# A change to a kernel

A Trainium2 kernel in Tile for eight cores. Each change is traced through the code before it is run; then its result is given, and at the end why.

## The inputs

From the reference program:

~~~python
D_MODEL = 1024
BATCH = 1
SEQ = 1024
DEPTH = 2
MIX_W = 256
N_BRANCH = 4
GM_CHUNK = 128
GM_GROUPS = 4
GM_GD = MIX_W // GM_GROUPS
ATT_HEADS = 4
ATT_HD = MIX_W // ATT_HEADS
DIL_PATTERNS = ((128, 1), (512, 4), (2048, 16))
ATT_BLOCK = 64
REL_BUCKETS = 32
REL_MAX_DIST = 1024
ML_HEADS = 4
ML_HD = MIX_W // ML_HEADS
ML_CHUNK = 64
ML_CONV = 3
POOL_WINDOWS = (2, 4, 8, 16)
POOL_GD = MIX_W // len(POOL_WINDOWS)
N_EXPERTS = 16
EXPERT_FF = 1024
EC_FACTOR = 2
DEEPNORM_ALPHA = (2 * DEPTH) ** 0.25
DEEPNORM_BETA = (8 * DEPTH) ** -0.25
LN_EPS = 1e-5
IN_SIZES = (MIX_W, MIX_W,
            3 * MIX_W,
            4 * MIX_W,
            2 * ML_HEADS, 2 * ML_HEADS,
            MIX_W,
            N_BRANCH * D_MODEL)
N_IN = 10 * MIX_W + 4 * ML_HEADS + N_BRANCH * D_MODEL
kernel_name = 'hybrid_gated_mixers_ec_moe_encoder'
_first_inputs = setup_float32
_narrow_inputs = setup_float32
~~~

The reference program's inputs, by name, type and shape, before any split over the cores:

~~~text
x: bfloat16 [1, 1024, 1024]
w_in: bfloat16 [2, 1024, 6672]
b_in: bfloat16 [2, 6672]
gm_ln_g: bfloat16 [2, 256]
gm_ws: bfloat16 [2, 4, 128, 128]
gm_bs: bfloat16 [2, 4, 128]
rel_bias: bfloat16 [32, 4]
ml_conv: bfloat16 [2, 3, 512]
ml_fbias: bfloat16 [2, 2, 4]
ml_norm_g: bfloat16 [2, 256]
pool_w: bfloat16 [2, 4, 64, 64]
pool_scale: bfloat16 [2, 256]
w_branch: bfloat16 [2, 4, 256, 1024]
w_out: bfloat16 [2, 1024, 1024]
ln1_g: bfloat16 [2, 1024]
ln1_b: bfloat16 [2, 1024]
w_router: bfloat16 [2, 1024, 16]
w_e1: bfloat16 [2, 16, 1024, 1024]
w_e3: bfloat16 [2, 16, 1024, 1024]
w_e2: bfloat16 [2, 16, 1024, 1024]
ln2_g: bfloat16 [2, 1024]
ln2_b: bfloat16 [2, 1024]
~~~

## The kernel

This version passes the check below. Parts that the changes do not touch are left out, as marked.

~~~python
import contextlib
import math
import numpy as np
import concourse.bass as bass
from concourse import mybir
from concourse.bass import ds
DBG = None
bf = mybir.dt.bfloat16
f32 = mybir.dt.float32
i32 = mybir.dt.int32
A = mybir.AluOpType
F = mybir.ActivationFunctionType
AX = mybir.AxisListType
G8 = [list(range(8))]
# ... lines 15 to 25 left out
def _bucket_consts():
# ... lines 27 to 34 left out
    mult = (n <= 64).astype(np.float64) + ((d % 4 == 0) & (n <= 256)) + ((d % 16 == 0) & (n <= 1023))
# ... lines 36 to 38 left out
C_SF = 0
C_SB = 4
# ... lines 41 to 46 left out
NCC = 44
def _core_consts():
    cc = np.zeros((8, 128, NCC), np.float32)
    bm = np.zeros((8, 128, 4, 128), np.float32)
    bh = np.zeros((8, 16, 4, 128), np.float32)
    for c in range(8):
# ... lines 53 to 66 left out
        for R in range(8):
            cc[c, :, C_R + R] = 128.0 * R
        for g, w in enumerate((2, 4, 8, 16)):
            for tp in range(128):
                pos = c * 128 + tp
                lo, hi = max(pos - w // 2, 0), min(pos + w // 2, 1024)
                for t in range(lo, hi):
# ... lines 74 to 77 left out
                    elif loc < 0:
                        bh[c, loc + 8, g, tp] += v
                    else:
                        bh[c, 8 + loc - 128, g, tp] += v
                bm[c, tp, g, tp] -= 1.0
    return cc, bm, bh
def kernel(tc, ins, outs):
    nc = tc.nc
    V, S, T, P, SP = nc.vector, nc.scalar, nc.tensor, nc.gpsimd, nc.sync
    def npbf(a):
        import ml_dtypes
        return np.ascontiguousarray(a).astype(ml_dtypes.bfloat16)
    oh, lm = _bucket_consts()
# ... lines 91 to 112 stand in the diff
    ch = pid // 4
    def dbg(name, ap):
        if DBG is None or name not in DBG:
            return
        t = nc.dram_tensor("dbg_" + name, list(ap.shape), ap.dtype)
        P.dma_start(out=t[:], in_=ap)
    def after(inst, dep):
        if dep is not None:
            tc.add_manual_dep(inst.ins, dep.ins.name, mybir.DependencyInfo(mybir.DependencyClass.Sync, mybir.DependencyReason.DATA), reason="prefetch order")
        return inst
    es = contextlib.ExitStack()
    with es:
        cst = es.enter_context(tc.sbuf_pool(name="cst", bufs=1))
# ... lines 126 to 128 left out
        ex = es.enter_context(tc.sbuf_pool(name="ex", bufs=2))
        sm = es.enter_context(tc.sbuf_pool(name="sm", bufs=2))
        psw = es.enter_context(tc.psum_pool(name="psw", bufs=2))
        pss = es.enter_context(tc.psum_pool(name="pss", bufs=4))
        dr = es.enter_context(tc.tile_pool(name="dr", bufs=1, space=bass.MemoryType.DRAM))
        def pw(dt=f32, n=1024):
            return psw.tile([128, n], dt, name="pw")
# ... lines 136 to 142 stand in the diff
            SP.dma_start(out=xn[:, r0:r1, :], in_=ins["x"][0, r0 * 128:r1 * 128, :].rearrange("(r p) d -> p r d", p=128))
        br = cst.tile([128, 1232], bf, name="br")
        P.memset(br[:], 0.0)
        plw = cst.tile([128, 2, 128], bf, name="plw")
        P.memset(plw[:], 0.0)
        ones = cst.tile([128, 512], bf, name="ones")
        V.memset(ones[:], 1.0)
        ifz = cst.tile([128, 2, 2, 16], f32, name="ifz")
        P.memset(ifz[:], 0.0)
        sh = cst.tile([1, 2, 8], f32, name="sh")
        P.memset(sh[:], 0.0)
        msk = cst.tile([1, 2, 8], f32, name="msk")
# ... lines 155 to 174 left out
        def load_bias_nat(l, Q):
# ... lines 176 to 181 left out
            Q.dma_start(out=fb[:], in_=ins["ml_fbias"][l].rearrange("a b -> (a b)").unsqueeze(0))
            P.tensor_tensor(br[0:1, 1224:1232], br[0:1, 1224:1232], fb[:], A.add)
        def load_bias_cols(l, Q):
            bi = ins["b_in"][l]
            bv = bi[512:2304].rearrange("(i c) -> c i", c=256)
            bc = wp.tile([128, 6], bf, name="bc")
            Q.dma_start(out=bc[0:64, 0:2], in_=bv[ds(hd * 64, 64), 0:2], allow_slow_non_contiguous=True)
            Q.dma_start(out=bc[64:128, 0:2], in_=bv[ds(hd * 64, 64), 3:5], allow_slow_non_contiguous=True)
            Q.dma_start(out=bc[:, 2:6], in_=bi[ds(pid * 512 + 2576, 512)].rearrange("(c p) -> p c", p=128), allow_slow_non_contiguous=True)
            bcf = wp.tile([128, 6], f32, name="bcf")
            P.tensor_copy(bcf[:, 0:2], bc[:, 0:2])
            P.tensor_scalar(bcf[:, 2:6], bc[:, 2:6], 0.5, None, A.mult)
# ... lines 194 to 205 stand in the diff
            Q.dma_start(out=gbs[:], in_=ins["gm_bs"][l].rearrange("g p -> p g"), allow_slow_non_contiguous=True)
            glg = wp.tile([128, 256], bf, name="glg")
            Q.dma_start(out=glg[:], in_=ins["gm_ln_g"][l].partition_broadcast(128))
            mng = wp.tile([128, 64], bf, name="mng")
            Q.dma_start(out=mng[:], in_=ins["ml_norm_g"][l, ds(hd * 64, 64)].partition_broadcast(128))
            for b in range(2):
                o = b * 64
                Q.dma_start(out=plw[o:o + 64, :, o:o + 64], in_=ins["pool_w"][l].rearrange("(a b) p q -> b p a q", b=2)[b])
            pls = wp.tile([128, 2], bf, name="pls")
            Q.dma_start(out=pls[:], in_=ins["pool_scale"][l].rearrange("(a p) -> p a", p=128), allow_slow_non_contiguous=True)
            plsf = wp.tile([128, 2], f32, name="plsf")
# ... lines 217 to 223 stand in the diff
            for j, n in enumerate(("ln%d_g" % i, "ln%d_b" % i)):
                after(SP.dma_start(out=t[:, j, :], in_=ins[n][l].partition_broadcast(128)), dep)
            return t
        def load_wad(l):
            t = we.tile([128, 8, 1024], bf, name="wbig")
            SP.dma_start(out=t[:, :, 0:512], in_=wi_of(l)[:, :, 0:512])
            SP.dma_start(out=t[:, :, 512:768], in_=wi_of(l)[:, :, 2320:2576])
            return t
        def load_wg(l, t):
            SP.dma_start(out=t[:, :, 464:976], in_=wi_of(l)[:, :, ds(pid * 512 + 2576, 512)])
        def load_wbr(l, dep=None):
            t = we.tile([128, 8, 1024], bf, name="wbig")
            wb = ins["w_branch"][l]
            after(SP.dma_start(out=t[:, 0:2, :], in_=wb[0].rearrange("(a p) d -> p a d", p=128)), dep)
            after(SP.dma_start(out=t[0:64, 2:6, :], in_=wb[1].rearrange("(a p) d -> p a d", p=64)), dep)
            after(SP.dma_start(out=t[64:128, 2:6, :], in_=wb[2].rearrange("(a p) d -> p a d", p=64)), dep)
            after(SP.dma_start(out=t[:, 6:8, :], in_=wb[3].rearrange("(a p) d -> p a d", p=128)), dep)
            return t
        def load_big(src, dep=None):
            t = we.tile([128, 8, 1024], bf, name="wbig")
            src = src.rearrange("(k p) d -> p k d", p=128)
            for z in range(4):
# ... lines 246 to 295 stand in the diff
            W["wo"] = load_big(ins["w_out"][0])
            W["e", 0, 1] = load_big(ins["w_e1"][0, 0])
        def rstd_of(mv, n, eps=EPS):
            r = sm.tile([128, n], f32, name="rstd")
            V.tensor_scalar(r[:], mv, eps, None, A.add)
            P.tensor_tensor(r[:], r[:], mhalf[:].to_broadcast([128, n]), A.pow)
            return r
        def residual_ln(z_src, g, b, outb, scale=1.0):
            st = sm.tile([128, 2, 6], f32, name="st")
            for z in range(2):
                zs = slice(z * 512, (z + 1) * 512)
                V.scalar_tensor_tensor(xres[:, zs], xres[:, zs], ALPHA * scale, z_src[z], A.mult, A.add)
# ... lines 308 to 311 left out
            for z in range(2):
                zs = slice(z * 512, (z + 1) * 512)
                V.scalar_tensor_tensor(xres[:, zs], xres[:, zs], mv[:, 0:1], g[:, zs], A.subtract, A.mult)
            for z in range(2):
                zs = slice(z * 512, (z + 1) * 512)
                V.scalar_tensor_tensor(outb[:, zs], xres[:, zs], r[:, 0:1], b[:, zs], A.mult, A.add)
            def finish():
                V.scalar_tensor_tensor(xres[:], xres[:], r[:, 0:1], b, A.mult, A.add)
            return finish
        def transpose_block(src, dst):
            pt = p1((128, 8, 128), bf)
            for k in range(8):
# ... lines 324 to 329 stand in the diff
            xo = act.tile([128, 8, 128], bf, name="xo")
            xT = act.tile([128, 8, 8, 128], bf, name="xT")
            if l == 0:
                for R in range(8):
                    pt = p1((128, 8, 128), bf)
                    for k in range(8):
                        T.transpose(pt[:, k, :], xn[:, R, k * 128:(k + 1) * 128], ident)
                    if R % 2:
                        S.copy(xT[:, R, :, :], pt[:])
                    else:
                        V.tensor_copy(xT[:, R, :, :], pt[:])
                V.tensor_copy(xo[:], xT[:, ds(pid, 1), :, :].rearrange("p a k t -> p (a k) t"))
            else:
                transpose_block(xb, xo)
                with tc.collective(replica_groups=G8, shared_outs=[xT[:]], sems=1) as cc_:
                    inc = cc_.remote_dma_broadcast_einops(
                        xT[:].rearrange("p r k t -> p r (k t)"), xo[:].rearrange("p k t -> p (k t)"),
                        remote_sem=cc_.sems[0], repeat="R p f -> S p R f")
                    cc_.wait_inc(cc_.sems[0], inc, acquire=[xT[:]])
# ... lines 349 to 371 left out
                V.scalar_tensor_tensor(at[:, 0:256], av[:, 256:512], mv[:, 0:1], W["glg"][:], A.subtract, A.mult)
# ... lines 373 to 381 left out
                    V.scalar_tensor_tensor(ya[:, sl], pm[:, sl], W["gbs"][:, g:g + 1], av[:, sl], A.add, A.mult)
# ... lines 383 to 388 left out
            def branch_d():
# ... lines 390 to 394 left out
                pd = p1((128, 2, 256))
# ... lines 396 to 413 left out
                S.copy(po[0:64, :, :], pp[0:64, :, :])
                S.copy(po[64:128, :, :], pp2[64:128, :, :])
                yield
                pm = p1((128, 2, 128))
                for j in range(2):
                    T.matmul(pm[:, j, :], plw[:, j, :], po[:, j, :], start=True, stop=True)
                for j in range(2):
                    S.mul(yT[:, 2 + j, :], pm[:, j, :], W["pls"][:, j:j + 1])
                yield
            ba = branch_a()
            bd = branch_d()
# ... lines 425 to 432 stand in the diff
                pn = p1((128, 2, 256))
                for z in range(2):
                    R = bp * 2 + z
                    for k in range(8):
                        T.matmul(pn[:, z, 0:208], xT[:, R, k, :], W["wm"][:, k, 256:464], start=(k == 0), stop=False)
                    first_mm = T.matmul(pn[:, z, 0:208], ones[:, 0:128], br[:, 1024:1232], start=False, stop=True)
                V.tensor_copy(ifn[:, bp * 2:bp * 2 + 2, :], pn[:, :, 192:208])
                rp = (fh * 4 + bp * 2) if bp < 2 else (bp * 2 - fh * 4)
                V.tensor_copy(v2[:, ds(rp, 2), :, 0:64], pn[:, :, 0:128].rearrange("p a (b c) -> p a b c", b=2))
                S.activation(oth[:, bp * 2:bp * 2 + 2, :], pn[:, :, 128:192], F.Tanh, scale=0.5)
# ... lines 443 to 447 left out
            acol = act.tile([128, 12], f32, name="acol")
            flo = act.tile([128, 2, 4], f32, name="flo")
            nMb = act.tile([128, 2, 512], f32, name="nMb", tag="C4")
            def chain():
# ... lines 452 to 501 left out
                V.tensor_scalar(acol[:], pcol[:, 0:12], -1.0, None, A.mult)
                S.activation(flo[:].rearrange("p a b -> p (a b)"), pcol[:, 12:20], F.Exp)
                for d_ in range(2):
                    pb2 = p1()
                    gx, c0 = ((gst, C_SF), (gsr, C_SB))[d_]
                    for i in range(4):
                        T.matmul(pb2[:, i * 128:(i + 1) * 128], ccs[0:16, c0 + i:c0 + i + 1].to_broadcast([16, 128]), gx[:, 1, :], start=True, stop=True)
                    S.copy(nMb[:, d_, :], pb2[:])
# ... lines 510 to 530 stand in the diff
                    V.tensor_scalar(dg[64:128, j * 3 + t_, :], ident[64:128, 64:128], W["cw"][64:128, j, t_:t_ + 1], None, A.mult)
            cth = act.tile([128, 1024], bf, name="cth", tag="F2")
            def proj(j):
                pq = pw()
# ... lines 535 to 546 stand in the diff
                    for t_ in range(3):
                        T.matmul(pc[64:128, z * 512:(z + 1) * 512], dg[64:128, j * 3 + t_, :], craw[64:128, j, z * 512 + t_:z * 512 + t_ + 512], start=(t_ == 0), stop=(t_ == 2))
                S.activation(cth[64:128, :], pc[64:128, :], F.Tanh, scale=0.5)
                own, othr = ds(fh * 512, 512), ds(512 - fh * 512, 512)
                if j == 0:
                    V.scalar_tensor_tensor(qBC[64:128, :], cth[64:128, own], 1.0, pc[64:128, own], A.add, A.mult)
                else:
                    V.scalar_tensor_tensor(kBC[64:128, 0:512], cth[64:128, own], 1.0, pc[64:128, own], A.add, A.mult)
                    V.scalar_tensor_tensor(kBC[64:128, 512:1024], cth[64:128, othr], 1.0, pc[64:128, othr], A.add, A.mult)
            ybc = act.tile([128, 4, 128], bf, name="ybc")
            pes, pTs = {}, {}
            def b_logits(i):
                ps = pw()
# ... lines 560 to 568 left out
            def b_trans(i):
                pt = p1((128, 8, 128), bf)
                for k in range(8):
                    T.transpose(pt[:, k, :], pes[i][:, k * 128:(k + 1) * 128], exch)
                pT = sm.tile([128, 8, 128], bf, name="pT")
                V.tensor_copy(pT[:, 0:4, :], pt[:, 0:4, :])
                S.copy(pT[:, 4:8, :], pt[:, 4:8, :])
                pTs[i] = pT
            def b_pv(i):
                for k in range(8):
# ... lines 579 to 641 stand in the diff
                    olo, ohi = (j + 1, 4) if d_ == 0 else (0, j)
# ... lines 643 to 665 stand in the diff
            V.reciprocal(den[:], den[:])
            hs = act.tile([128, 2, 4, 64], f32, name="hs", tag="D4")
            V.tensor_tensor(hs[:], cF[:, :, :, 0:64], den[:].unsqueeze(3).to_broadcast([128, 2, 4, 64]), A.mult)
            V.tensor_tensor(hs[:, 0], hs[:, 0], hs[:, 1], A.add)
            hst = sm.tile([128, 4, 6], f32, name="hst")
            hmv = sm.tile([128, 4, 2], f32, name="hmv")
            for i in range(4):
# ... lines 673 to 679 stand in the diff
            for i in range(4):
                V.tensor_scalar(hs[:, 0, i, :], hs[:, 0, i, :], hmv[:, i, 0:1], r[:, i:i + 1], A.subtract, A.mult)
            V.tensor_tensor(ybc[:, :, 64:128], hs[:, 0], og[:], A.mult)
            dbg("ybc%d" % l, ybc[:])
            pt = p1((128, 4, 128), bf)
            for i in range(4):
                T.transpose(pt[:, i, :], ybc[:, i, :], ident)
            ys = act.tile([128, 8, 128], bf, name="ys", tag="K2")
            V.tensor_copy(ys[:, 0:4, :], pt[:])
            S.copy(ys[:, 4:8, :], pt[:])
            yr = act.tile([128, 8, 128], bf, name="yr", tag="J2")
# ... lines 691 to 718 stand in the diff
            ylc = V.tensor_copy(yl[:], yr[:].rearrange("p (h f) t -> p h f t", f=2)[:, :, ds(ch, 1), :].rearrange("p h f t -> p h (f t)"))
            W["e", 0, 2] = load_big(ins["w_e2"][l, 0], ylc)
            mT = act.tile([128, 8, 128], bf, name="mT", tag="kBC")
            mTf = mT[:].rearrange("p k t -> p (k t)")
            po_ = [p1(), p1()]
            for z in range(2):
                zs = slice(z * 512, (z + 1) * 512)
                merge(1, z)
                V.tensor_tensor(gp[:, 0, zs], gp[:, 0, zs], gp[:, 1, zs], A.add)
                merge(2, z)
# ... lines 729 to 736 stand in the diff
            transpose_block(x1b, x1T)
            pl = p1((128, 16))
            for k in range(8):
                T.matmul(pl[:], x1T[:, k, :], W["wr"][:, k, :], start=(k == 0), stop=(k == 7))
            nmx = sm.tile([128, 1], f32, name="nmx")
            V.tensor_reduce(nmx[:], pl[:], AX.X, A.max, negate=True)
            aff = sm.tile([128, 16], f32, name="aff")
            ssum = sm.tile([128, 1], f32, name="ssum")
            S.activation(aff[:], pl[:], F.Exp, bias=nmx[:, 0:1], accum_out=ssum[:])
            V.reciprocal(ssum[:], ssum[:])
            V.tensor_scalar(aff[:], aff[:], ssum[:, 0:1], 1e-30, A.mult, A.max)
# ... lines 748 to 761 left out
            with tc.collective(replica_groups=G8, shared_outs=[kall[:]], sems=1) as cc_:
                inc = cc_.remote_dma_broadcast_einops(kall[:], kT[:], remote_sem=cc_.sems[0], repeat="R p f -> S p R f")
                cc_.wait_inc(cc_.sems[0], inc, acquire=[kall[:]])
            xa = act.tile([128, 8, 1024], bf, name="xT")
            with tc.collective(replica_groups=G8, shared_outs=[xa[:]], sems=1) as cc_:
                inc = cc_.remote_dma_broadcast_einops(xa[:], x1b[:], remote_sem=cc_.sems[0], repeat="R p f -> S p R f")
                cc_.wait_inc(cc_.sems[0], inc, acquire=[xa[:]])
# ... lines 769 to 771 left out
            for z in (1, 0):
                for j in range(2):
                    T.matmul(pkb[j][:, z * 512:(z + 1) * 512], selb[:, j:j + 1].to_broadcast([48, 128]), kall[:, z * 4:(z + 1) * 4, :], start=True, stop=True)
                if z:
                    pkc = p1((128, 8, 2))
                    for R in range(8):
                        T.matmul(pkc[:, R, :], kall[:, R, :], selb[:], start=True, stop=True)
            kc = act.tile([128, 8, 2], f32, name="kc")
            V.tensor_copy(kc[:], pkc[:])
            nkc = act.tile([128, 8, 2], f32, name="nkc")
            V.tensor_scalar(nkc[:], kc[:], -1.0, None, A.mult)
            khl = act.tile([128, 8, 2, 2], bf, name="khl")
            P.tensor_copy(khl[:, :, :, 0], kc[:])
            P.tensor_tensor(khl[:, :, :, 1], kc[:], khl[:, :, :, 0], A.subtract)
# ... lines 786 to 791 stand in the diff
                for j in range(2):
                    cmp = sm.tile([128, 1024], bf, name="cmp", tag=("pe", "pT")[j])
                    if j == 0:
# ... lines 795 to 800 stand in the diff
            V.tensor_copy(rk[:, 0:1, :], rsum[:, :, 0:1].rearrange("p j r -> p r j"))
            V.tensor_tensor(rk[:, 1:8, :], rsum[:, :, 1:8].rearrange("p j r -> p r j"), pcs[:, :, 1:8].rearrange("p j r -> p r j"), A.subtract)
            V.tensor_tensor(rk[:, :, 0], rk[:, :, 0], ccs[:, C_R:C_R + 8], A.add)
            V.tensor_scalar(rk[:, :, 1], rk[:, :, 1], 0.5, 511.5, A.mult, A.add)
            dbg("rk%d" % l, rk[:])
            rkb = act.tile([128, 8, 2], bf, name="rkb")
            V.tensor_copy(rkb[:], rk[:])
            Pm = act.tile([128, 8, 2, 128], bf, name="Pm", tag="B4")
            PT = act.tile([128, 2, 8, 128], bf, name="PT", tag="C4")
# ... lines 810 to 816 stand in the diff
            for kk in range(4):
                if kk % 2:
                    V.tensor_copy(xs[:, kk * 2:kk * 2 + 2, :], pg[kk][:])
                else:
                    S.copy(xs[:, kk * 2:kk * 2 + 2, :], pg[kk][:])
            pgs = psw.tile([128, 2, 2], f32, name="pw")
            for j in range(2):
                for R in range(8):
                    T.matmul(pgs[:, j, :], Pm[:, R, j, :], khl[:, R, j, :], start=(R == 0), stop=(R == 7))
            gts = act.tile([128, 2], f32, name="gts")
            V.tensor_reduce(gts[:], pgs[:], AX.X, A.add)
            for j in range(2):
                pt = psw.tile([128, 8, 128], bf, name="pw")
# ... lines 830 to 862 left out
            crb = [ex.tile([128, 8, 512], bf, name="ex"), ex.tile([128, 2, 8, 256], bf, name="ex")]
            pieces = ((0, 512), (512, 256), (768, 256))
            for c0, w in pieces:
                cs = csb[:, c0 * 8:(c0 + w) * 8].rearrange("p (r d) -> p r d", r=8)
                for R in range(8):
                    pc = p1()
                    for e in range(2):
                        T.matmul(pc[:, 0:w], PT[:, e, R, :], ye[:, e, c0:c0 + w], start=(e == 0), stop=(e == 1))
                    (V.tensor_copy if R % 2 else S.copy)(cs[:, R, :], pc[:, 0:w])
                cr = crb[0][:] if c0 == 0 else crb[1][:, (c0 - 512) // 256, :, :]
                with tc.collective(replica_groups=G8, shared_outs=[cr], sems=1) as cc_:
# ... lines 874 to 879 stand in the diff
                for R in range(8):
                    T.matmul(pf[c0 // 512][:, o:o + w], ident, cr[:, R, :], start=(R == 0), stop=(R == 7))
            xb = act.tile([128, 1024], bf, name="xb")
            ln2_finish = residual_ln([pf[0][:], pf[1][:]], lnp2[:, 0, :], lnp2[:, 1, :], xb)
            if l + 1 < L:
# ... lines 885 to 890 stand in the diff
                load_wg(l + 1, W["wm"])
                W["wad"] = load_wad(l + 1)
        xa = act.tile([128, 8, 1024], bf, name="xT")
        with tc.collective(replica_groups=G8, shared_outs=[xa[:]], sems=1) as cc_:
            inc = cc_.remote_dma_broadcast_einops(xa[:], xb[:], remote_sem=cc_.sems[0], repeat="R p f -> S p R f")
            cc_.wait_inc(cc_.sems[0], inc, acquire=[xa[:]])
        SP.dma_start(out=outs[0][0].rearrange("(r p) d -> p r d", p=128), in_=xa[:])
def _hankel_ap(src):
    return bass.AP(src.tensor, src.offset, [[1, 128], [1, 896]])
~~~

## The check

Each version is built for the chip and then run in the instruction-level simulator with its race detector on. The run must end, and the outputs must be finite and agree with the reference within bounds. A version can fail by a data race, a semaphore race, a deadlock, NaN or inf, wrong values, a read of memory that it has not written, or a refusal by the build. The simulator fills memory that was never written with NaN and refuses most reads of bytes that still belong to an earlier tile. Tile gives a tile its slot at its first write; tiles of one tag take their slots in the order in which the code first writes them, while other ready work may be reordered; a deadlock over slots is found when the kernel is built.

## Change 1, to the kernel above

~~~diff
--- before.py
+++ after.py
@@ -91,22 +91,22 @@
     cc, bm, bh = _core_consts()
     oh_d = nc.inline_tensor(npbf(oh), name="c_oh")
     lm_d = nc.inline_tensor(lm, name="c_lm")
-    cc_d = nc.inline_tensor(cc, name="c_cc")
-    bm_d = nc.inline_tensor(npbf(bm.reshape(8, 128, 512)), name="c_bm")
-    bh_d = nc.inline_tensor(npbf(bh.reshape(8, 16, 512)), name="c_bh")
     eye = np.eye(128, dtype=np.float32)
     idb_d = nc.inline_tensor(npbf(np.concatenate([eye, eye[::-1]], 1)), name="c_idb")
     ti = np.zeros((8, 128, 2), np.int32)
     ti[:, :, 0] = -1024
     ti[:, :, 1] = 1023 - np.arange(1024).reshape(8, 128)
-    ti_d = nc.inline_tensor(ti, name="c_ti")
-    idf_d = nc.inline_tensor(np.concatenate([eye, eye[::-1]], 1), name="c_idf")
-    iot = np.tile(np.arange(128, dtype=np.float32)[None, :], (128, 1))
-    iot_d = nc.inline_tensor(npbf(iot), name="c_iot")
     q = np.arange(128)
     trif = np.where(q[:, None] <= q[None, :], 0.0, -1e30).astype(np.float32)
     trib = np.where(q[:, None] >= q[None, :], 0.0, -1e30).astype(np.float32)
-    tri_d = nc.inline_tensor(np.concatenate([trif, trib], 1), name="c_tri")
+    shared = np.concatenate([eye, eye[::-1], trif, trib], 1)
+    blob_f = np.concatenate([np.broadcast_to(shared, (8, 128, 512)).view(np.int32), np.ascontiguousarray(cc).view(np.int32)], 2)
+    ti_d = nc.inline_tensor(ti, name="c_ti")
+    bf_d = nc.inline_tensor(np.ascontiguousarray(blob_f).view(np.float32), name="c_blobf")
+    iot = np.broadcast_to(np.arange(128, dtype=np.float32), (8, 128, 128))
+    bhp = np.zeros((8, 128, 512), np.float32)
+    bhp[:, 0:16] = bh.reshape(8, 16, 512)
+    bb_d = nc.inline_tensor(npbf(np.concatenate([iot, bm.reshape(8, 128, 512), bhp], 2)), name="c_blobb")
     pid = nc.partition_id()
     fh = pid % 2
     hd = pid // 2
@@ -136,7 +136,7 @@
         def p1(shape=(128, 512), dt=f32):
             return pss.tile(list(shape), dt, name="p1")
         idb = cst.tile([128, 256], bf, name="idb")
-        S.dma_start(out=idb[:], in_=idb_d[:])
+        SP.dma_start(out=idb[:], in_=idb_d[:])
         ident, exch = idb[:, 0:128], idb[:, 128:256]
         xn = we.tile([128, 8, 1024], bf, name="wbig")
         for r0, r1 in ((0, 1), (1, 2), (2, 4), (4, 6), (6, 8)):
@@ -194,12 +194,14 @@
             Q.dma_start(out=br[0:1, 0:512], in_=ins["b_in"][l:l + 1, 0:512])
             Q.dma_start(out=br[0:1, 512:768], in_=ins["b_in"][l:l + 1, 2320:2576])
             return bcf
-        def load_small(l, Q):
-            w = {}
+        def load_cw(l, Q):
             cw = wp.tile([128, 2, 3], bf, name="cw")
             cv_src = ins["ml_conv"][l].rearrange("t (i c) -> c i t", i=2)
             for i_ in range(2):
                 Q.dma_start(out=cw[64:128, i_, :], in_=cv_src[ds(hd * 64, 64), i_, :], allow_slow_non_contiguous=True)
+            return cw
+        def load_small(l, Q):
+            w = {}
             gws = wp.tile([128, 4, 128], bf, name="gws")
             Q.dma_start(out=gws[:], in_=ins["gm_ws"][l].rearrange("g p q -> p g q"))
             gbs = wp.tile([128, 4], bf, name="gbs")
@@ -217,7 +219,7 @@
             P.tensor_copy(plsf[:], pls[:])
             wr = wp.tile([128, 8, 16], bf, name="wr")
             Q.dma_start(out=wr[:], in_=ins["w_router"][l].rearrange("(k p) e -> p k e", p=128))
-            w.update(cw=cw, gws=gws, gbs=gbs, glg=glg, mng=mng, pls=plsf, wr=wr)
+            w.update(gws=gws, gbs=gbs, glg=glg, mng=mng, pls=plsf, wr=wr)
             return w
         def load_ln(l, i, dep=None):
             t = wp.tile([128, 2, 1024], bf, name="lnp")
@@ -246,50 +248,47 @@
                 after(SP.dma_start(out=t[:, z * 2:z * 2 + 2, :], in_=src[:, z * 2:z * 2 + 2, :]), dep)
             return t
         W = {}
+        oht = ex.tile([32, 2048], bf, name="ex")
+        SP.dma_start(out=oht[:], in_=oh_d[:])
+        rbt = act.tile([32, 1], bf, name="rbt")
+        SP.dma_start(out=rbt[:], in_=ins["rel_bias"][:, ds(hd, 1)], allow_slow_non_contiguous=True)
+        lmt = ex.tile([1, 2048], f32, name="ex")
+        SP.dma_start(out=lmt[:], in_=lm_d[:])
         W["wm"] = load_wm_nat(0)
         load_bias_nat(0, SP)
+        blobf = cst.tile([128, 512 + NCC], f32, name="blobf")
+        SP.dma_start(out=blobf[:], in_=bf_d[ds(pid, 1)].rearrange("a p n -> p (a n)"))
+        idn, exf, tri, ccs = blobf[:, 0:128], blobf[:, 128:256], blobf[:, 256:512], blobf[:, 512:512 + NCC]
+        tis = cst.tile([128, 2], i32, name="tis")
         load_wm_qk(0, W["wm"])
-        idf = cst.tile([128, 256], f32, name="idf")
-        P.dma_start(out=idf[:], in_=idf_d[:])
-        idn, exf = idf[:, 0:128], idf[:, 128:256]
-        ccs = cst.tile([128, NCC], f32, name="ccs")
-        P.dma_start(out=ccs[:], in_=cc_d[ds(pid, 1)].rearrange("a p n -> p (a n)"))
-        W["bcf"] = load_bias_cols(0, P)
-        oht = ex.tile([32, 2048], bf, name="ex")
-        P.dma_start(out=oht[:], in_=oh_d[:])
-        rbt = act.tile([32, 1], bf, name="rbt")
-        P.dma_start(out=rbt[:], in_=ins["rel_bias"][:, ds(hd, 1)], allow_slow_non_contiguous=True)
-        lmt = ex.tile([1, 2048], f32, name="ex")
-        P.dma_start(out=lmt[:], in_=lm_d[:])
-        W.update(load_small(0, P))
-        tis = cst.tile([128, 2], i32, name="tis")
-        P.dma_start(out=tis[:], in_=ti_d[ds(pid, 1)].rearrange("a p n -> p (a n)"))
+        W["bcf"] = load_bias_cols(0, SP)
+        W["cw"] = load_cw(0, SP)
+        load_wg(0, W["wm"])
+        blobb = cst.tile([128, 1152], bf, name="blobb")
+        SP.dma_start(out=blobb[:], in_=bb_d[ds(pid, 1)].rearrange("a p n -> p (a n)"))
+        iota = blobb[:, 0:128]
+        bms = blobb[:, 128:640].rearrange("p (g n) -> p g n", g=4)
+        bhs = blobb[0:16, 640:1152].rearrange("p (g n) -> p g n", g=4)
+        W["wad"] = load_wad(0)
+        W.update(load_small(0, SP))
+        SP.dma_start(out=tis[:], in_=ti_d[ds(pid, 1)].rearrange("a p n -> p (a n)"))
         tab = dr.tile([1, 2560], f32, name="tab")
         U = cst.tile([128, 2, 896], f32, name="U")
-        def load_table():
+        def table_mm():
             for half in range(2):
                 pt = pw()
                 for z in range(2):
                     T.matmul(pt[0:1, z * 512:(z + 1) * 512], rbt[:], oht[:, half * 1024 + z * 512:half * 1024 + (z + 1) * 512], start=True, stop=True)
                 V.tensor_tensor(lmt[:, half * 1024:(half + 1) * 1024], lmt[:, half * 1024:(half + 1) * 1024], pt[0:1, :], A.add)
+        def load_table():
             SP.dma_start(out=tab[:, 256:256 + 2048], in_=lmt[:])
             o0 = 256 + 1023 - 511
             SP.dma_start(out=U[:, 0, :], in_=_hankel_ap(tab[0:1, o0:o0 + 896]))
             SP.dma_start(out=U[:, 1, :], in_=_hankel_ap(tab[0:1, ds(o0 + 512 - fh * 1024, 896)]))
-        load_wg(0, W["wm"])
-        tri = cst.tile([128, 256], f32, name="tri")
-        P.dma_start(out=tri[:], in_=tri_d[:])
-        iota = cst.tile([128, 128], bf, name="iota")
-        P.dma_start(out=iota[:], in_=iot_d[:])
-        bms = cst.tile([128, 4, 128], bf, name="bms")
-        P.dma_start(out=bms[:], in_=bm_d[ds(pid, 1)].rearrange("a p (g n) -> p (a g) n", g=4))
-        bhs = cst.tile([16, 4, 128], bf, name="bhs")
-        P.dma_start(out=bhs[:], in_=bh_d[ds(pid, 1)].rearrange("a p (g n) -> p (a g) n", g=4))
         selb = cst.tile([48, 2], bf, name="selb")
         V.tensor_copy(selb[:], ccs[0:48, C_SELE:C_SELE + 2])
         xb = act.tile([128, 1024], bf, name="xb")
         def load_rest():
-            W["wad"] = load_wad(0)
             SP.dma_start(out=xb[:], in_=ins["x"][0, ds(pid * 128, 128), :])
             W["lnp"] = load_ln(0, 1)
             W["wbr"] = load_wbr(0)
@@ -324,6 +323,10 @@
                 T.transpose(pt[:, k, :], src[:, k * 128:(k + 1) * 128], ident)
             V.tensor_copy(dst[:, 0:4, :], pt[:, 0:4, :])
             S.copy(dst[:, 4:8, :], pt[:, 4:8, :])
+        def warm(n):
+            pd = p1()
+            for i in range(n):
+                T.matmul(pd[:], ident, ones[:], start=(i == 0), stop=(i == n - 1))
         xres = act.tile([128, 1024], f32, name="xres")
         k0, k1 = math.sqrt(2.0 / math.pi), 0.044715
         for l in range(L):
@@ -425,8 +428,9 @@
             if l > 0:
                 for _ in ba:
                     pass
+                warm(6)
             v2 = act.tile([128, 8, 2, 65], bf, name="v2")
-            P.memset(v2[:, :, :, 64:65], 1.0)
+            V.memset(v2[:, :, :, 64:65], 1.0)
             oth = act.tile([128, 8, 64], bf, name="oth")
             ifn = act.tile([128, 8, 16], f32, name="ifn")
             for bp in range(4):
@@ -510,21 +514,30 @@
                 dbg("nMb%d" % l, nMb[:])
                 dbg("acol%d" % l, acol[:])
                 yield
-            gt = ex.tile([128, 8, 4, 128], bf, name="ex")
+            gt = ex.tile([128, 2, 8, 2, 128], bf, name="ex")
+            grc = ex.tile([128, 2, 8, 2, 128], bf, name="ex")
             def gates():
                 for cb in range(4):
                     for z in range(2):
                         pg = p1()
                         for k in range(8):
                             T.matmul(pg[:], W["wm"][:, k, 464 + cb * 128:464 + (cb + 1) * 128], xT[:, z * 4:(z + 1) * 4, k, :], start=(k == 0), stop=(k == 7))
-                        S.activation(gt[:, z * 4:(z + 1) * 4, cb, :], pg[:].rearrange("p (r t) -> p r t", t=128), F.Tanh, scale=0.5, bias=W["bcf"][:, 2 + cb:3 + cb])
+                            if k == 3:
+                                yield
+                        S.activation(gt[:, cb // 2, z * 4:(z + 1) * 4, cb % 2, :], pg[:].rearrange("p (r t) -> p r t", t=128), F.Tanh, scale=0.5, bias=W["bcf"][:, 2 + cb:3 + cb])
                         yield
+            def send_gates(h):
+                g_in = gt[:, h].rearrange("p r c t -> p r (c t)")
+                g_out = grc[:, h].rearrange("p r c t -> p r (c t)")
+                with tc.collective(replica_groups=G8, shared_outs=[grc[:, h]], sems=1) as cc_:
+                    inc = cc_.remote_dma_broadcast_einops(g_out, g_in, remote_sem=cc_.sems[0], rearrange="R p S f -> S p R f")
+                    cc_.wait_inc(cc_.sems[0], inc, acquire=[grc[:, h]])
             qBC = act.tile([128, 512], bf, name="qBC")
             kBC = act.tile([128, 1024], bf, name="kBC")
             qB, kB = qBC[0:64, :], kBC[0:64, :]
             craw = act.tile([128, 2, 1026], bf, name="craw", tag="B4")
-            P.memset(craw[64:128, :, 0:1], 0.0)
-            P.memset(craw[64:128, :, 1025:1026], 0.0)
+            V.memset(craw[64:128, :, 0:1], 0.0)
+            V.memset(craw[64:128, :, 1025:1026], 0.0)
             dg = act.tile([128, 6, 64], bf, name="dg")
             for j in range(2):
                 for t_ in range(3):
@@ -535,12 +548,17 @@
                 for z in range(2):
                     for k in range(8):
                         T.matmul(pq[:, z * 512:(z + 1) * 512], W["wm"][:, k, j * 128:(j + 1) * 128], xT[:, z * 4:(z + 1) * 4, k, :], start=(k == 0), stop=(k == 7))
-                S.activation(craw[64:128, j, 1:1025], pq[64:128, :], F.Identity, bias=W["bcf"][64:128, j:j + 1])
+                        if k == 3:
+                            yield
+                    S.activation(craw[64:128, j, 1 + z * 512:513 + z * 512], pq[64:128, z * 512:(z + 1) * 512], F.Identity, bias=W["bcf"][64:128, j:j + 1])
+                    if z == 0:
+                        yield
                 if j == 0:
                     V.tensor_scalar(qB.rearrange("p (i t) -> p i t", t=128)[:, :, ::-1], pq[0:64, ds(fh * 512, 512)].rearrange("p (i t) -> p i t", t=128), W["bcf"][0:64, 0:1], 0.125, A.add, A.mult)
                 else:
-                    V.tensor_scalar(kB[:, 0:512], pq[0:64, ds(fh * 512, 512)], W["bcf"][0:64, 1:2], None, A.add)
+                    S.activation(kB[:, 0:512], pq[0:64, ds(fh * 512, 512)], F.Identity, bias=W["bcf"][0:64, 1:2])
                     V.tensor_scalar(kB[:, 512:1024], pq[0:64, ds(512 - fh * 512, 512)], W["bcf"][0:64, 1:2], None, A.add)
+                yield
             def conv(j):
                 pc = pw()
                 for z in range(2):
@@ -579,63 +597,78 @@
                     T.matmul(pv[:, i, :], pTs[i][:, k, :], v2[:, k, 0, :], start=(k == 0), stop=(k == 7))
             gg = gates()
             cg = chain()
+            def g(n):
+                for _ in range(n):
+                    next(gg)
+            pv = None
+            p0, p1g = proj(0), proj(1)
             next(cg)
-            proj(0)
-            next(cg)
-            proj(1)
             if l == 0:
+                table_mm()
                 load_table()
                 load_rest()
-            next(cg)
+            for _ in p0:
+                pass
+            for _ in range(4):
+                next(cg)
+                next(p1g)
             conv(0)
-            next(cg)
+            g(1)
             conv(1)
             next(cg)
-            next(gg)
             b_logits(0)
-            next(cg)
+            g(2)
             b_logits(1)
             b_trans(0)
-            next(gg)
+            if l == 0:
+                next(ba)
+            g(1)
             pv = p1((128, 4, 65))
             b_pv(0)
             b_logits(2)
             b_trans(1)
-            next(gg)
+            next(bd)
+            g(1)
             b_pv(1)
             b_logits(3)
             b_trans(2)
+            next(ba, None)
+            g(1)
             b_pv(2)
             b_trans(3)
-            next(gg)
+            next(bd)
+            g(2)
             b_pv(3)
+            send_gates(0)
+            W["e", 0, 3] = load_big(ins["w_e3"][l, 0])
             rc = sm.tile([128, 4], f32, name="rc")
             V.reciprocal(rc[:], pv[:, :, 64])
             V.tensor_tensor(ybc[:, :, 0:64], pv[:, :, 0:64], rc[:].unsqueeze(2).to_broadcast([128, 4, 64]), A.mult)
             dgm = act.tile([128, 2, 4, 128], f32, name="dgm", tag="A4")
-            P.tensor_tensor(dgm[:], nMb[:].rearrange("p d (j t) -> p d j t", j=4), tri[:].rearrange("p (d t) -> p d t", d=2).unsqueeze(2).to_broadcast([128, 2, 4, 128]), A.add)
+            P.tensor_tensor(dgm[:], nMb[:].rearrange("p d (j t) -> p d j t", j=4), tri.rearrange("p (d t) -> p d t", d=2).unsqueeze(2).to_broadcast([128, 2, 4, 128]), A.add)
             P.tensor_tensor(dgm[:], dgm[:], acol[:, 0:8].rearrange("p (d j) -> p d j", d=2).unsqueeze(3).to_broadcast([128, 2, 4, 128]), A.add)
             wdg = act.tile([128, 2, 4, 128], bf, name="wdg", tag="J2")
             S.activation(wdg[:], dgm[:], F.Exp)
             pX = p1((128, 4, 65))
-            pO = [p1((128, 4, 65)), p1((128, 4, 65))]
             cF = act.tile([128, 2, 4, 65], f32, name="cF", tag="K2")
-            for j in range(4):
+            pss_ = {}
+            pO = []
+            def c_scores(u):
                 ps = pw()
-                T.matmul(ps[:, 0:512], kBC[64:128, 512 + j * 128:512 + (j + 1) * 128], qBC[64:128, :], start=True, stop=True)
-                wt = sm.tile([128, 4, 128], bf, name="wt")
-                S.activation(wt[:], nMb[:, ds(1 - fh, 1), :].rearrange("p o (a b) -> p (o a) b", b=128), F.Exp, bias=acol[:, 8 + j:9 + j])
-                sT = sm.tile([128, 4, 128], bf, name="sT")
-                V.scalar_tensor_tensor(sT[:], ps[:, 0:512].rearrange("p (a b) -> p a b", b=128), 1.0 / 32, wt[:], A.mult, A.mult)
-                for i in range(4):
-                    T.matmul(pX[:, i, :], sT[:, i, :], v2[:, 4 + j, 1, :], start=(j == 0 and i == 0), stop=(j == 3 and i == 3))
-                if j % 2:
-                    next(gg)
-            cX = act.tile([128, 4, 65], f32, name="cX")
-            S.copy(cX[:], pX[:])
-            for j in range(4):
-                ps = pw()
-                T.matmul(ps[:, 0:512], kBC[64:128, j * 128:(j + 1) * 128], qBC[64:128, :], start=True, stop=True)
+                c0 = 512 + u * 128 if u < 4 else (u - 4) * 128
+                T.matmul(ps[:, 0:512], kBC[64:128, c0:c0 + 128], qBC[64:128, :], start=True, stop=True)
+                pss_[u] = ps
+            def c_apply(u):
+                ps = pss_[u]
+                if u < 4:
+                    wt = sm.tile([128, 4, 128], bf, name="wt")
+                    S.activation(wt[:], nMb[:, ds(1 - fh, 1), :].rearrange("p o (a b) -> p (o a) b", b=128), F.Exp, bias=acol[:, 8 + u:9 + u])
+                    sT = sm.tile([128, 4, 128], bf, name="sT")
+                    V.scalar_tensor_tensor(sT[:], ps[:, 0:512].rearrange("p (a b) -> p a b", b=128), 1.0 / 32, wt[:], A.mult, A.mult)
+                    for i in range(4):
+                        T.matmul(pX[:, i, :], sT[:, i, :], v2[:, 4 + u, 1, :], start=(u == 0 and i == 0), stop=(u == 3 and i == 3))
+                    return
+                j = u - 4
                 for d_ in range(2):
                     lo, hi = (j, 4) if d_ == 0 else (0, j + 1)
                     wt = sm.tile([128, 4, 128], bf, name="wt")
@@ -643,23 +676,33 @@
                     if ohi > olo:
                         S.activation(wt[:, olo:ohi, :], nMb[:, d_, olo * 128:ohi * 128].rearrange("p (a b) -> p a b", b=128), F.Exp, bias=acol[:, d_ * 4 + j:d_ * 4 + j + 1])
                     sT = sm.tile([128, 4, 128], bf, name="sT")
+                    V.scalar_tensor_tensor(sT[:, j, :], ps[:, j * 128:(j + 1) * 128], 1.0 / 32, wdg[:, d_, j, :], A.mult, A.mult)
                     if ohi > olo:
                         V.scalar_tensor_tensor(sT[:, olo:ohi, :], ps[:, olo * 128:ohi * 128].rearrange("p (a b) -> p a b", b=128), 1.0 / 32, wt[:, olo:ohi, :], A.mult, A.mult)
-                    V.scalar_tensor_tensor(sT[:, j, :], ps[:, j * 128:(j + 1) * 128], 1.0 / 32, wdg[:, d_, j, :], A.mult, A.mult)
                     for i in range(lo, hi):
                         T.matmul(pO[d_][:, i, :], sT[:, i, :], v2[:, j, 1, :], start=(j == 0 and i == 0), stop=(j == 3 and i == 3))
-                if j % 2:
-                    next(gg)
-            grc = ex.tile([128, 8, 4, 128], bf, name="ex")
-            with tc.collective(replica_groups=G8, shared_outs=[grc[:]], sems=1) as cc_:
-                inc = cc_.remote_dma_broadcast_einops(grc[:].rearrange("p r c t -> p r (c t)"), gt[:].rearrange("p r c t -> p r (c t)"), remote_sem=cc_.sems[0], rearrange="R p S f -> S p R f")
-                cc_.wait_inc(cc_.sems[0], inc, acquire=[grc[:]])
-            W["e", 0, 3] = load_big(ins["w_e3"][l, 0])
+            c_scores(0)
+            for u in range(8):
+                if u < 7:
+                    c_scores(u + 1)
+                if u in (0, 1, 2, 4):
+                    g(1)
+                if u == 2:
+                    next(ba, None)
+                if u == 4:
+                    next(bd)
+                    cX = act.tile([128, 4, 65], f32, name="cX")
+                    S.copy(cX[:], pX[:])
+                    pO = [p1((128, 4, 65)), p1((128, 4, 65))]
+                c_apply(u)
             for d_ in range(2):
                 V.scalar_tensor_tensor(cF[:, d_, :, :], cX[:], ccs[:, C_F + d_:C_F + d_ + 1], pO[d_][:], A.mult, A.add)
+            g(4)
+            send_gates(1)
             for _ in ba:
                 pass
-            next(bd)
+            for _ in bd:
+                pass
             den = sm.tile([128, 2, 4], f32, name="den")
             V.scalar_tensor_tensor(den[:], cF[:, :, :, 64], -1.0, cF[:, :, :, 64], A.mult, A.max)
             V.tensor_tensor(den[:], den[:], flo[:], A.max)
@@ -673,7 +716,6 @@
                 V.bn_stats(hst[:, i, :], hs[:, 0, i, :])
                 V.bn_aggr(hmv[:, i, :], hst[:, i, :])
             r = rstd_of(hmv[:, :, 1], 4)
-            next(bd)
             og = act.tile([128, 4, 64], f32, name="og", tag="L2")
             P.tensor_scalar(og[:], oth[:, ds(fh * 4, 4), :], 0.5, 0.5, A.mult, A.add)
             P.tensor_tensor(og[:], og[:], W["mng"][:].unsqueeze(1).to_broadcast([128, 4, 64]), A.mult)
@@ -691,28 +733,28 @@
             with tc.collective(replica_groups=G8, shared_outs=[yr[:]], sems=1) as cc_:
                 inc = cc_.remote_dma_broadcast_einops(yr[:], ys[:], remote_sem=cc_.sems[0], rearrange="R p S f -> S p R f")
                 cc_.wait_inc(cc_.sems[0], inc, acquire=[yr[:]])
-            for _ in bd:
-                pass
             dbg("yT%d" % l, yT[:])
             gp = ex.tile([128, 4, 1024], bf, name="ex")
             wbr = W["wbr"]
-            def merge(n, z):
+            def merge(n, h):
                 pj = p1((128, 4, 128))
                 for kk in range(4):
-                    cs_ = slice((z * 4 + kk) * 128, (z * 4 + kk + 1) * 128)
+                    c0 = ((kk // 2) * 4 + 2 * h + kk % 2) * 128
+                    cs_ = slice(c0, c0 + 128)
                     if n in (0, 3):
                         o, w0 = (0, 0) if n == 0 else (2, 6)
                         for k in range(2):
                             T.matmul(pj[:, kk, :], wbr[:, w0 + k, cs_], yT[:, o + k, :], start=(k == 0), stop=(k == 1))
                     else:
-                        p0 = (n - 1) * 64
+                        q0 = (n - 1) * 64
                         for k in range(4):
-                            T.matmul(pj[:, kk, :], wbr[p0:p0 + 64, 2 + k, cs_], yl[p0:p0 + 64, k, :], start=(k == 0), stop=(k == 3))
-                V.scalar_tensor_tensor(gp[:, n, z * 512:(z + 1) * 512].rearrange("p (c t) -> p c t", t=128), grc[:, n * 2 + z, :, :], 1.0, pj[:], A.add, A.mult)
-            for n in (0, 3):
-                for z in range(2):
-                    merge(n, z)
-            V.tensor_tensor(gp[:, 0, :], gp[:, 0, :], gp[:, 3, :], A.add)
+                            T.matmul(pj[:, kk, :], wbr[q0:q0 + 64, 2 + k, cs_], yl[q0:q0 + 64, k, :], start=(k == 0), stop=(k == 3))
+                V.scalar_tensor_tensor(gp[:, n, h * 512:(h + 1) * 512].rearrange("p (a c t) -> p a c t", a=2, t=128), grc[:, h, n * 2:n * 2 + 2, :, :], 1.0, pj[:].rearrange("p (a c) t -> p a c t", a=2), A.add, A.mult)
+            for h in range(2):
+                hs_ = slice(h * 512, (h + 1) * 512)
+                merge(0, h)
+                merge(3, h)
+                V.tensor_tensor(gp[:, 0, hs_], gp[:, 0, hs_], gp[:, 3, hs_], A.add)
             if l == 0:
                 V.tensor_copy(xres[:], xb[:])
             yl = act.tile([128, 4, 128], bf, name="yl", tag="A4")
@@ -729,8 +771,9 @@
                 V.tensor_tensor(mTf[:, zs], gp[:, 0, zs], gp[:, 2, zs], A.add)
             for z in range(2):
                 for y in range(2):
-                    for k in range(z * 4, z * 4 + 4):
-                        T.matmul(po_[y][:], mT[:, k, :], W["wo"][:, k, y * 512:(y + 1) * 512], start=(k == 0), stop=(k == 7))
+                    for k in range(4):
+                        kd = (k // 2) * 4 + 2 * z + k % 2
+                        T.matmul(po_[y][:], mT[:, z * 4 + k, :], W["wo"][:, kd, y * 512:(y + 1) * 512], start=(z == 0 and k == 0), stop=(z == 1 and k == 3))
             x1b = act.tile([128, 1024], bf, name="x1b", tag="G2")
             ln1_finish = residual_ln([po_[0][:], po_[1][:]], W["lnp"][:, 0, :], W["lnp"][:, 1, :], x1b, 2.0)
             x1T = act.tile([128, 8, 128], bf, name="x1T", tag="F2")
@@ -786,6 +829,7 @@
             rk = act.tile([128, 8, 2], f32, name="rk")
             rsum = act.tile([128, 2, 8], f32, name="rsum")
             pcs = p1((128, 2, 8))
+            pdm = p1()
             first = True
             for R in range(7, -1, -1):
                 lo = R * 128
@@ -795,6 +839,9 @@
                         V.tensor_scalar(cmp[:, lo:], pkb[0][:, lo:], kc[:, R, 0:1], None, A.is_gt, A.add, accum_out=rsum[:, 0, R:R + 1])
                     else:
                         S.activation(cmp[:, lo:], pkb[1][:, lo:], F.Sign, bias=nkc[:, R, 1:2], accum_out=rsum[:, 1, R:R + 1])
+                    if j == 1 and 0 < R < 6:
+                        T.matmul(pdm[:], ident, ones[:], start=True, stop=True)
+                        T.matmul(pdm[:], ident, ones[:], start=True, stop=True)
                     for R2 in range(R + 1, 8):
                         T.matmul(pcs[:, j, R2:R2 + 1], cmp[:, R2 * 128:(R2 + 1) * 128], ones[:, 0:1], start=first, stop=(R == 0 and j == 1 and R2 == 7))
                         first = False
@@ -810,7 +857,7 @@
             xs = act.tile([128, 8, 256], bf, name="xs", tag="A4")
             pg = [p1((128, 2, 256)) for _ in range(4)]
             for R in range(8):
-                V.tensor_tensor(Pm[:, R, :, :], iota[:].unsqueeze(1).to_broadcast([128, 2, 128]), rkb[:, R, :].unsqueeze(2).to_broadcast([128, 2, 128]), A.is_equal)
+                V.tensor_tensor(Pm[:, R, :, :], iota.unsqueeze(1).to_broadcast([128, 2, 128]), rkb[:, R, :].unsqueeze(2).to_broadcast([128, 2, 128]), A.is_equal)
             for R in range(8):
                 for k in range(8):
                     gmm = T.matmul(pg[k // 2][:, k % 2, :], xa[:, R, k * 128:(k + 1) * 128], Pm[:, R, :, :], start=(R == 0 and k % 2 == 0), stop=(R == 7 and k % 2 == 1))
@@ -874,6 +921,7 @@
                     inc = cc_.remote_dma_broadcast_einops(cr, cs, remote_sem=cc_.sems[0], rearrange="R p S f -> S p R f")
                     cc_.wait_inc(cc_.sems[0], inc, acquire=[cr])
                 crs.append(cr)
+            warm(8)
             pf = [p1(), p1()]
             for (c0, w), cr in zip(pieces, crs):
                 o = c0 % 512
@@ -885,6 +933,7 @@
                 W = {}
                 load_bias_nat(l + 1, SP)
                 W["bcf"] = load_bias_cols(l + 1, SP)
+                W["cw"] = load_cw(l + 1, SP)
                 W.update(load_small(l + 1, SP))
                 W["wm"] = load_wm_nat(l + 1)
                 load_wm_qk(l + 1, W["wm"])
~~~

### Trace

1. The hunks in order.
 - Constants: `c_blobf` [8,128,556] f32 and `c_blobb` [8,128,1152] bf16 replace six inline tensors.
 - `idb` load moves from S to SP.
 - `load_cw` is split out of `load_small`.
 - Prelude: `oht`, `rbt`, `lmt`, blobs, `bcf`, `cw`, `wad` and small weights go on SP; `table_mm` is split from `load_table`.
 - `warm(n)`: unread matmuls into a `p1` tile.
 - `v2` and `craw` memsets move from P to V.
 - `gt`, `grc` become [128,2,8,2,128] in tag "ex"; `gates` yields twice per tile; `send_gates(h)` runs twice.
 - `proj` becomes a generator; one `kB` half moves to S.
 - The attention and C phases interleave `gg`, `ba`, `bd`; `c_scores` runs one unit ahead.
 - `merge` is indexed by gate half; the output matmul permutes `wo` chunks.
 - `pdm` dummies, `warm(8)`, `iota` as an AP, and `load_cw` for the next layer.

2. Blob layout. `shared` is 128+128+128+128 = 512 columns; `blobf[:, 0:128]`, `128:256`, `256:512` and `512:512 + NCC` give eye, reversed eye, tri, cc. The int32 view keeps the element size and is reversed by `.view(np.float32)`. The bf16 blob is 128+512+512 = 1152; `bms` at 128:640 and `bhs` at rows 0:16, 640:1152 match `bhp[:, 0:16]`. SBUF bytes per partition: the old `idf` 1024 + `ccs` 176 + `tri` 1024 + `iota` 256 + `bms` 1024 + `bhs` 1024 = 4528; the new 2224 + 2304 = 4528. No growth. `tri.rearrange` and `iota.unsqueeze` act on APs.

3. Are the blobs written before their reads? `blobf` is loaded before `selb` reads `ccs[0:48, ...]`; `blobb` and `tis` are loaded in the prelude, before the layer loop. `W["cw"]` is set before the `dg` loop for layer 0, and after `W = {}` by `W["cw"] = load_cw(l + 1, SP)` for layer 1. Closed for the printed readers.

4. Tag "ex", two slots. First writes: `oht`, `lmt`, `gt`, `grc`, `gp`, then the `crb` tiles. `gt` needs `oht` released, which the `table_mm` matmuls do, called before `g(1)`. `grc` needs `lmt` released, which the first DMA in `load_table` does. `gp` needs `gt` released, by `send_gates(1)`, which stands before `merge(0, h)`. `grc` stays until `merge(2, z)`. No cycle.

5. Does `send_gates(0)` send finished data? `gates` has 8 tiles with two yields each, 16 in all. The g calls before it are 1+2+1+1+1+2 = 8 steps, so four tiles: cb 0 z 0,1 and cb 1 z 0,1. The eighth step passes the activation, so `gt[:, 0]` is full. Then u = 0,1,2,4 add four steps (12) and `g(4)` makes 16, so `gt[:, 1]` is full before `send_gates(1)`. The sixteenth `next` lands on the last yield, so no StopIteration.

6. Gate indexing. Core R holds branch R//2 and half R%2. `grc[:, h, n*2:n*2+2]` gives axes (a, c, t), where the channel chunk is a·4+2h+c. `merge` uses `((kk // 2) * 4 + 2 * h + kk % 2) * 128`: for h=1, chunks 2,3,6,7. `gp` stores them at h·512 in order (a c t). The output matmul takes mT chunk z·4+k with `kd = (k // 2) * 4 + 2 * z + k % 2`: z=1 gives 2,3,6,7. The contraction pairs correctly. Start is at z=0,k=0 and stop at z=1,k=3, once per bank `po_[y]`.

7. `proj`. Yields: k==3 of z=0, after the z=0 activation, k==3 of z=1, and the end: four. `for _ in range(4)` pulls all four from `p1g`; `p0` is exhausted. `next(cg)` counts 1+4+1 = 6; the removed version also had six. `craw` receives 1:513 and 513:1025, with columns 0 and 1025 memset by V. `kB[:, 0:512]` on S is Identity plus bias, the same arithmetic; ScalarE may read PSUM. S and V both read `pq` at register offsets; the Trainium skill's PSUM page makes a same-bank overlap of two engines an error even for two reads. Both name the one tile `pq`, and Tile serializes a same-bank pair of two engines within a tensor. Closed.

8. psw slots (two). `c_scores(u + 1)` precedes `c_apply(u)`: ps0 and ps1 fill both slots, and ps2 waits for `c_apply(0)`, which needs no new "pw". Trip u=3 takes c0 = 0 for scores 4 and the middle trip u=4 then 128 for 5; u=7 issues no score. If the `ba` segment at u==2 uses "pw", it waits on `c_apply(2)`, ready independently. `table_mm` takes its two tiles before `p0` starts.

9. pss slots (four). Live candidates: `pv`, one open `pg`, a transpose, branch tiles. At `b_trans(2)` five steps have been taken, so the third `pg` is open; its second half depends on no other "p1", so it can finish first. In C: `pX` is released by the `cX` copy after `c_apply(3)`, then `pO` takes two. `pO` is bound at u==4 before `c_apply(4)`. `warm` tiles have no reader and release after their matmuls. `pdm` first writes at R=5, after `pcs` at R=6, in its own bank, so its start flag does not clear `pcs` bits: the PSUM page gives the zero region as the bank holding the output.

10. Accumulation. `pX` starts only at u=0,i=0 and stops at u=3,i=3. `pO[1]` starts at j=0,i=0, and `pO[0]` likewise. Columns not yet written have cleared bits and overwrite. Opening `pg` across yields puts other matmuls in other banks between, which is harmless to the bits.

11. Does `next(bd)` run out? It is called three times without a default, then drained. Two yields of `branch_d` are printed, one after the `po` copies and one at the end; lines 390 to 394 and 396 to 413 are left out, so a third yield is not shown. With only two, the third call would raise. The hidden stage building `pd` is a place for one, but it cannot be read. For `ba`, layer 1 is exhausted early and later calls use `next(ba, None)`; layer 0's bare `next(ba)` is its first step.

12. Could starting `bd` earlier block a shared act tag, say A4 between a branch tile and `dgm`? That needs hidden tags. If `bd` has exactly three yields, all its work is traced at u==4 before `pO` is first written, so `dgm` would not wait on something behind `pO`. The printed lines show no clash.

13. Collectives. `shared_outs=[grc[:, h]]` names disjoint halves, and each wait acquires the same half. `merge(·, 0)` reads only half 0. The two calls stand in the same order on every core. `load_big(w_e3)` moves ahead of the C loop, with no other wbig request between its old and new places; even if it waits for `wm`, the last gate matmuls do not need it.

14. Weighing. No printed line yields wrong data, an unwritten read or a slot cycle. The riskiest new access is the split gate exchange read in `merge`, closed by the 8 and 16 step counts and by `acquire=[grc[:, h]]`. The residual risk is in the hidden body of `branch_d`: its yield count and act tags. The forecast is a pass.

Verdict before the run: it passes the check (chance of passing: 79 in 100).

### Result

The version passed the check.

## Why change 1 passed

A near version produced NaN or inf:

~~~text
concourse.bass_interp.WorkerFailure: Worker process crashed during simulation: 1 (exit code 1), 2 (exit code 1), 3 (exit code 1), 4 (exit code 1), 5 (exit code 1), 6 (exit code 1), 7 (exit code 1), 8 (exit code 1)
Worker 1 raised bass_rust.NonfiniteError: c_blobf has 128 nan elements, 0.17921146953405018%
(The other workers' errors are in this exception's `raised`, and on stderr.)
~~~

From that version to this one:

~~~diff
--- before.py
+++ after.py
@@ -101,5 +101,6 @@
     trib = np.where(q[:, None] >= q[None, :], 0.0, -1e30).astype(np.float32)
     shared = np.concatenate([eye, eye[::-1], trif, trib], 1)
-    blob_f = np.concatenate([np.broadcast_to(shared, (8, 128, 512)).view(np.int32), np.ascontiguousarray(cc).view(np.int32), ti], 2)
+    blob_f = np.concatenate([np.broadcast_to(shared, (8, 128, 512)).view(np.int32), np.ascontiguousarray(cc).view(np.int32)], 2)
+    ti_d = nc.inline_tensor(ti, name="c_ti")
     bf_d = nc.inline_tensor(np.ascontiguousarray(blob_f).view(np.float32), name="c_blobf")
     iot = np.broadcast_to(np.arange(128, dtype=np.float32), (8, 128, 128))
@@ -256,8 +257,8 @@
         W["wm"] = load_wm_nat(0)
         load_bias_nat(0, SP)
-        blobf = cst.tile([128, 514 + NCC], f32, name="blobf")
+        blobf = cst.tile([128, 512 + NCC], f32, name="blobf")
         SP.dma_start(out=blobf[:], in_=bf_d[ds(pid, 1)].rearrange("a p n -> p (a n)"))
         idn, exf, tri, ccs = blobf[:, 0:128], blobf[:, 128:256], blobf[:, 256:512], blobf[:, 512:512 + NCC]
-        tis = blobf[:, 512 + NCC:514 + NCC].bitcast(i32)
+        tis = cst.tile([128, 2], i32, name="tis")
         load_wm_qk(0, W["wm"])
         W["bcf"] = load_bias_cols(0, SP)
@@ -271,4 +272,5 @@
         W["wad"] = load_wad(0)
         W.update(load_small(0, SP))
+        SP.dma_start(out=tis[:], in_=ti_d[ds(pid, 1)].rearrange("a p n -> p (a n)"))
         tab = dr.tile([1, 2560], f32, name="tab")
         U = cst.tile([128, 2, 896], f32, name="U")
~~~

The riskiest place is the f32 blob, because numpy joins it as int32 bits and relabels it with `.view(np.float32)`. In this version every joined part was float32 already: `shared` (0, 1, -1e30) and `cc`, so the bits come back as the same finite numbers.

The near version also appended `ti`. Its first column is -1024, as int32 0xFFFFFC00: exponent all ones, mantissa nonzero, which is a NaN as f32. The second column, 1023 down to 0 over the cores, gives tiny finite patterns.

The message fits: 128 NaN of 128 × 558 = 71,424 elements is 0.179211 %, one per partition in a single core's slice of 512 + 44 + 2 columns. The count matches what one core's load of `c_blobf` covers, so that DMA is likely what was checked. The later `bitcast(i32)` came too late to matter.

This version keeps `ti_d = nc.inline_tensor(ti, name="c_ti")` as int32, loads it into an i32 tile `tis`, and narrows `blobf` to `512 + NCC`. The deciding rule, that data read as f32 is refused when its bits are NaN, comes from the message. A plain copy of those bits on the chip was not run.

The trace in hindsight. The forecast was right. Steps 5 and 6 decided it: 8, 12 and 16 gate steps and `kd` 2, 3, 6, 7 recount correctly, as do 4528 bytes in step 2. Step 2 checked that the view keeps the bits but did not ask what integer bits would mean as f32, nor why `ti` stays outside; that was the near version's fault, which this version no longer carries. Steps 11 and 12 rested on left-out lines of `branch_d`. The pass settles that it yields at least three times, since a third bare `next(bd)` would otherwise raise, and that no slot deadlock arises in these runs.

To carry over. When constants of different dtypes are packed into one tensor by viewing bits, check each integer value's pattern under the dtype of every view through which an instruction or a DMA reads it: small negative int32 values such as -1024 are NaN as f32, and the simulator refuses most reads of them through an f32 view.
